# A change to a kernel

A Trainium2 kernel in raw Bass. Each change is traced through the code before it is run; then its result is given, and at the end why.

## The inputs

From the reference program:

~~~python
D_MODEL = 1024
BATCH = 1
SEQ = 512
DEPTH = 2
DEC_BATCH = 1
DEC_SEQ = 32
PAST_LEN = 256
CHUNK = 64
Q_BLOCK = 128
N_MEM = 256
MEM_HEADS = 4
MEM_HEAD = D_MODEL // MEM_HEADS
MEM_SCALE = MEM_HEAD ** -0.5
RG_WIDTH = D_MODEL // 4
RG_BLOCKS = 4
RG_BLOCK = RG_WIDTH // RG_BLOCKS
CONV_W = 4
LRU_C = 8.0
RW_HEADS = 4
RW_HEAD = 64
RW_WIDTH = RW_HEADS * RW_HEAD
RW_DECAY_LORA = 32
RW_A_LORA = 32
RW_G_LORA = 64
RW_IN = 3 * RW_WIDTH + RW_DECAY_LORA + RW_A_LORA + RW_G_LORA
RW_SPLITS = [RW_WIDTH, 2 * RW_WIDTH, 3 * RW_WIDTH, 3 * RW_WIDTH + RW_DECAY_LORA,
             3 * RW_WIDTH + RW_DECAY_LORA + RW_A_LORA]
GN_EPS = 64e-5
L2_EPS = 1e-12
MLA_HEADS = 8
QK_NOPE = 64
QK_ROPE = 32
V_HEAD = 64
Q_LORA = 256
KV_LORA = 128
MLA_IN = Q_LORA + KV_LORA + QK_ROPE
MLA_WIDTH = MLA_HEADS * V_HEAD
MLA_SCALE = (QK_NOPE + QK_ROPE) ** -0.5
ROPE_BASE = 10000.0
MIX_IN = 2 * RG_WIDTH + RW_IN + MLA_IN
MIX_SPLITS = [RG_WIDTH, 2 * RG_WIDTH, 2 * RG_WIDTH + RW_IN]
EPS = 1e-6
~~~

The reference program's inputs, by name, type and shape:

~~~text
x_prompt: float32 [1, 512, 1024]
x_sample: float32 [1, 32, 1024]
state_rg_conv: float32 [2, 1, 3, 256]
state_rg_h: float32 [2, 1, 256]
state_rw_shift: float32 [2, 1, 896]
state_rw_wkv: float32 [2, 1, 4, 64, 64]
cache_mla_ckv: float32 [2, 1, 256, 128]
cache_mla_krope: float32 [2, 1, 256, 32]
cache_mem_k: float32 [2, 1, 256, 4, 256]
cache_mem_v: float32 [2, 1, 256, 4, 256]
mem_prompt: float32 [1, 256, 1024]
norm_mix: float32 [2, 1024]
w_in: float32 [2, 1024, 1824]
rg_conv_w: float32 [2, 4, 256]
rg_conv_b: float32 [2, 256]
rg_wa: float32 [2, 4, 64, 64]
rg_ba: float32 [2, 256]
rg_wx: float32 [2, 4, 64, 64]
rg_bx: float32 [2, 256]
rg_lambda: float32 [2, 256]
rw_mu: float32 [2, 896]
rw_w0: float32 [2, 256]
rw_w2: float32 [2, 32, 256]
rw_a0: float32 [2, 256]
rw_a2: float32 [2, 32, 256]
rw_g2: float32 [2, 64, 256]
rw_k_k: float32 [2, 256]
rw_k_a: float32 [2, 256]
rw_r_k: float32 [2, 4, 64]
rw_gn_w: float32 [2, 256]
rw_gn_b: float32 [2, 256]
mla_q_norm: float32 [2, 256]
mla_kv_norm: float32 [2, 128]
mla_w_uq: float32 [2, 256, 8, 96]
mla_w_uk: float32 [2, 128, 8, 64]
mla_w_uv: float32 [2, 128, 8, 64]
w_out: float32 [2, 1024, 1024]
norm_mem: float32 [2, 1024]
norm_mem_kv: float32 [2, 1024]
mem_w_q: float32 [2, 1024, 4, 256]
mem_w_k: float32 [2, 1024, 4, 256]
mem_w_v: float32 [2, 1024, 4, 256]
mem_w_o: float32 [2, 4, 256, 1024]
norm_ffn: float32 [2, 1024]
ffn_w1: float32 [2, 1024, 4096]
ffn_w2: float32 [2, 4096, 1024]
norm_final: float32 [1024]
~~~

## The kernel

This version passes the check below. Parts that the changes do not touch are left out, as marked.

~~~python
import numpy as np
import concourse.bass as bass
from concourse import mybir
from contextlib import ExitStack
DEPTH, SEQ, DEC, PAST, D = 2, 512, 32, 256, 1024
T = SEQ + DEC
HALF = T // 2
KT = D // 128
MEM, MHEADS = 256, 4
RG_COLS, CONV = 2, 4
RGW = (CONV - 1) + SEQ + (CONV - 1) + DEC
XCW = RGW - (CONV - 1)
XH = XCW // 2 + 1
RWT = 7
RWW = 1 + SEQ + 1 + DEC
CH = 64
GRP = 128
NG = SEQ // GRP + 1
FR = SEQ + CH
NCH = FR // CH
HEADS, NOPE, ROPE = 8, 64, 32
QKD = NOPE + ROPE
BLOCKS = SEQ // 128
MKD = QKD + BLOCKS
KEYS = T + PAST
MLA_SCALE = float(QKD) ** -0.5
MEM_SCALE = 256.0 ** -0.5
FF = 32
EPS, GN_EPS, L2_EPS = 1e-6, 64e-5, 1e-12
EXP_HALF = float(np.exp(-0.5))
GELU_C = float(np.sqrt(2.0 / np.pi))
NEG = -1e30
VEC = {}
# ... lines 34 to 40 left out
NV = _n
LW = {}
# ... lines 43 to 47 left out
NLW = _n
CST = {}
# ... lines 50 to 54 left out
NCST = _n
N_IN = 15
STREAM = [(st, i) for st, n in (("in", N_IN), ("out", 8), ("mk", 8), ("mv", 8), ("mq", 8), ("mo", 8)) for i in range(n)]
for _g in (0, 1, 2, 3, 4):
    if _g < 4:
        STREAM += [("f1", 8 * _g + i) for i in range(8)]
    if _g > 0:
        STREAM += [("f2", 8 * (_g - 1) + i) for i in range(8)]
NT = len(STREAM)
TILE = {t: i for i, t in enumerate(STREAM)}
RING = 3
SPLIT = 3
EVAC_ENGINE = {st: "act" if st in ("mk", "mv") else "dve" for st, _ in STREAM}
EVACUATED = [t for t in STREAM if t[0] != "mv" or t[1] % 2]
EVAC_PER_LAYER = {e: sum(EVAC_ENGINE[t[0]] == e for t in EVACUATED) for e in ("act", "dve")}
RUNS = [(0, N_IN), (N_IN, NT + N_IN), (NT + N_IN, 2 * NT)]
def evac_value(layer, tile):
    eng = EVAC_ENGINE[STREAM[tile][0]]
    return eng, layer * EVAC_PER_LAYER[eng] + sum(
        EVAC_ENGINE[t[0]] == eng and t in EVACUATED for t in STREAM[:tile + 1])
OUTS = [("y_out", (128, 8, T)), ("last_out", (DEPTH, 128, 30)), ("wkv_out", (DEPTH, 128, 2, 2, 64)),
        ("ckv_out", (DEPTH, 128, T)), ("kr_out", (DEPTH, ROPE, T)),
        ("memk_out", (DEPTH, 128, 8, MEM)), ("memv_out", (DEPTH, 128, 2, D))]
UNITS = [(h, b) for h in range(HEADS) for b in range(5)]
PIECES = [(0, 256), (256, 512), (512, T)]
USES = [("v", j) for j in range(5)] + [("p", 3), ("p", 4), ("v", 5), ("v", 6), ("p", 0), ("p", 1), ("p", 2)]
for _u, (_h, _b) in enumerate(UNITS):
# ... lines 82 to 84 left out
MUNITS = [(h, b) for h in range(MHEADS) for b in range(5)]
MEM_STEPS = [("", 0)] * 18
# ... lines 87 to 90 left out
def chunks_of(g):
    return (0, 1) if g < NG - 1 else (0,)
# ... lines 93 to 105 left out
LEVELS = 6
REC_SLOTS = _rec_steps()
REC_STEPS = [step for slot in REC_SLOTS for step in slot]
ATT_STEPS = 3 + 2 * len(UNITS) + 1
PER_LAYER = {
# ... lines 111 to 115 left out
    "kk_rstd": 1, "rk_ready": 1, "rk_sum": 2, "bonus": 2,
    "decay_cum": 1, "decay_exp": 1, "factors": 1,
    "tok_T": NG, "tok_out": NG, "score_l": NG, "score_l_out": NG, "score_m": NG, "score_m_out": NG,
    "cross": (LEVELS - 1) * NG, "cross_out": (LEVELS - 1) * NG, "merge": LEVELS * NG, "merge_out": LEVELS * NG,
    "mv": NG, "mv_out": NG, "solve": NG, "solve_out": NG, "blocks": NG, "blocks_out": NG,
    "state_mm": NCH, "state_out": NCH, "y_out": NCH,
    "gn_sum": 4, "gn_mean": 1, "gn_sq": 1, "gn_rstd": 1, "g_out": 1, "rw_y": 1,
    "lat_sq": 1, "lat_sum": 1, "lat_rstd": 1, "cq_n": 1, "ckv_n": 1, "kr_ready": 1,
    "v_mm": 7, "v_out": 7, "q_mm": 3 * HEADS, "q_read": 3 * HEADS, "nope_out": 3 * HEADS, "q_out": 3 * HEADS, "k_mm": 2 * HEADS,
    "k_out": 2 * HEADS,
    "a_score": 40, "a_max": 40, "a_exp": 40, "a_norm": 40, "a_T": 40, "a_T_out": 40, "a_pv": 40, "a_o": 40,
    "m_score": 20, "m_max": 20, "m_exp": 20, "m_norm": 20, "m_T": 20, "m_T_out": 20, "m_pv": 16, "m_o": 16,
    "mem_scaled": 1, "mem_hi": 1, "memn": 1, "hid_sq": 32, "hid_hi": 32, "hid_lo": 32,
}
def build(nc, wall, lw_d, vec_d, cst_d, x_d, mem_d, mks_d, mvs_d, outs):
    F32, F32R = mybir.dt.float32, mybir.dt.float32r
    ALU = mybir.AluOpType
    ACT = mybir.ActivationFunctionType
    AX = mybir.AxisListType.X
    ctx = ExitStack()
    with ctx:
        base = nc.sbuf_base + -nc.sbuf_base % 32
        def place(name, col, shape, dtype):
            return nc.alloc_sbuf_tensor_at(name, shape, dtype, offset=base + 4 * col)
        def sem(name):
            return ctx.enter_context(nc.semaphore(name))
        ARENA = 53200
        col = {}
        def carve(at, limit, **shapes):
            got = []
            for name, shape in shapes.items():
                col[name] = at
                got.append(place(name, at, (128,) + shape, F32)[(slice(None),) * (len(shape) + 1)])
                at += int(np.prod(shape))
                at += -at % 8
            assert at <= limit, (at, limit)
            col["end"] = at
            return got
        xT, hT, ring, lw, vec, derv, cst, rs, stat, last_rows, mrs = carve(
            0, ARENA, xT=(8, T), hT=(8, T), ring=(RING, 8, 128), lw=(NLW,), vec=(DEPTH, NV), derv=(DEPTH, 12),
            cst=(NCST,), rs=(T,), stat=(64,), last_rows=(30,), mrs=(MEM,))
        FIX = col["end"]
        hL = place("hL", col["hT"], [128, 8, T], F32R)
        hH = place("hH", FIX, [128, 8, T], F32R)
        wH = place("wH", FIX + 8 * T, [128, SPLIT, 8, 128], F32R)
        wL = place("wL", FIX + 8 * T + SPLIT * 1024, [128, SPLIT, 8, 128], F32R)
        MIX = FIX + 8 * T + 2 * SPLIT * 1024
        xs, kk, cq, ckv, kr, rg, gate, raw, ell, bneg, aq, ak, aP, aPT = carve(
            MIX, ARENA, xs=(RWT, FR), kk=(2, FR), cq=(2, T), ckv=(T,), kr=(T,), rg=(2, RGW), gate=(2, T),
            raw=(RWT, RWW), ell=(2, FR), bneg=(2, FR), aq=(2, T), ak=(2, KEYS), aP=(2, 512), aPT=(2, 512))
        av, = carve(col["raw"] - 1024, col["ell"] - 2 * T, av=(7, 512))
        bonus, = carve(col["ell"] - 2 * T, col["ell"], bonus=(2, T))
        ra, ru, rln, rix, gx, rh = carve(FIX, MIX, ra=(2, XCW), ru=(2, XCW), rln=(2, XCW), rix=(2, XCW),
                                         gx=(2, T), rh=(2, T))
        lat_sq, lat_r = carve(col["aP"], ARENA, lat_sq=(3, T), lat_r=(2, T))
        xc, = carve(col["ak"], ARENA, xc=(2, XCW))
        afr, bf, kf, be, ke = carve(FIX, MIX, afr=(2, 2, FR), bf=(2, FR), kf=(2, FR), be=(2, FR), ke=(2, FR))
        Lc, le = kf, ke
        one = dict(LG=(4, 128), MG=(4, 128), XX=(2, 4, CH), P=(4, CH))
        ctx0 = carve(col["end"], MIX, **one, TK=(3, 256), BK=(2, 256))
        S, = carve(col["end"], MIX, S=(2, 2, CH))
        assert col["S"] >= col["rh"] + 2 * T
        ctx1 = carve(col["ell"], col["aq"], **{n + "1": v for n, v in one.items()})
        ctx1 += carve(col["rg"], col["gate"] + 64, TK1=(3, 256), decay=(NCH, 2))
        ctx1 += carve(col["kk"], col["cq"], BK1=(2, 256))
        decay = ctx1.pop(5)
        LG, MG, XX, P, TK, BK = ([a, b] for a, b in zip(ctx0, ctx1))
        yrw = hT[:, 2:4, :]
        e1, e2 = hT[:, 4:6, :], hT[:, 6:8, :]
        mem32, = carve(MIX, ARENA, mem32=(8, MEM))
        msq, = carve(col["kk"], col["cq"], msq=(2, MEM))
        memL = place("memL", MIX, [128, 8, MEM], F32R)
        memH = place("memH", MIX + 8 * MEM, [128, 8, MEM], F32R)
        oT, mq, mks, mvs, mkp, mvp, mP, mPT, sq = carve(
            MIX, ARENA, oT=(8, T), mq=(8, T), mks=(8, MEM), mvs=(2, D), mkp=(8, MEM), mvp=(2, D), mP=(3, 256),
            mPT=(2, 2, T), sq=(2, T))
        hid, = carve(MIX, col["sq"], hid=(2, 8, T))
        hidL = place("hidL", MIX, [128, 2, 8, T], F32R)
        hidH = place("hidH", MIX + 16 * T, [128, 2, 8, T], F32R)
        PS = ctx.enter_context(nc.psum_tensor("PS", [128, 8 * 512], F32))
        def C(name, a, b, rows=slice(0, 128)):
            return cst[rows, CST[name] + a:CST[name] + b]
        def V(l, name, i=0):
            return vec[:, l, VEC[name] + i:VEC[name] + i + 1]
        def W(name, a, b, rows=slice(0, 128)):
            return lw[rows, LW[name] + a:LW[name] + b]
        def bc(ap, n):
            return ap.unsqueeze(1).to_broadcast([ap.shape[0], n, ap.shape[-1]])
        def plain(ap):
            return ap.bitcast(F32)
        def pair(ap, n=2):
            return ap.rearrange("p (a b) -> p a b", a=n)
        ident, ones, bones = (C(n, 0, 128) for n in ("ident", "ones", "bones"))
        rows_of = [slice(0, 64), slice(64, 128)]
        rope, swap, chunk_rows = slice(64, 96), slice(96, 128), slice(QKD, MKD)
        C_TINY, C_EPS, C_L2, C_GN, C_ONE = 59, 60, 61, 62, 63
        def K(i):
            return stat[:, i:i + 1]
        def Q(q, n=T):
            return PS[:, q * 1024 + 512 - (n + 1) // 2:q * 1024 + 512 - (n + 1) // 2 + n]
        def bank(i, a=0, b=512):
            return PS[:, i * 512 + a:i * 512 + b]
        def halves_of(m):
            return (m[:, i, :, :].rearrange("p (c t) n -> p c t n", c=2) for i in range(2))
        w_load = [sem(f"w_load{i}") for i in range(RING)]
        pe_done = sem("pe_done")
        w_hi, w_lo = sem("w_hi"), sem("w_lo")
        evac = {"act": sem("evac_act"), "dve": sem("evac_dve")}
        vec_ld, cst_ld, x_ld = sem("vec_ld"), sem("cst_ld"), [sem(f"x_ld{i}") for i in range(4)]
        lw_ld, mem_ld, tokens_ld = sem("lw_ld"), sem("mem_ld"), sem("tokens_ld")
        msq_ready, msq_added, mem_sum, mem_rstd = (sem(n) for n in ("msq_ready", "msq_added", "mem_sum", "mem_rstd"))
        stored = {n: sem("stored_" + n) for n in ("last", "wkv", "latent", "mem", "y")}
        y_ready = sem("y_ready")
        vstep, astep, setup_abs, setup_exp, setup_vec = (
            sem(n) for n in ("vstep", "astep", "setup_abs", "setup_exp", "setup_vec"))
        s = {n: sem(n) for n in PER_LAYER}
        before = dict(sq_ready=8, sq_added=7, rms_sum=1, rms_rstd=1)
        def at(l, name, i=1):
            return before.get(name, 0) + l * PER_LAYER[name] + i
        def tile_no(l, st, i=0):
            return l * NT + TILE[(st, i)]
        def wait_tile(e, l, st, i):
            e.wait_ge(pe_done, tile_no(l, st, i) + 1)
        def wait_evac(e, l, st, i):
            eng, v = evac_value(l, TILE[(st, i)])
            e.wait_ge(evac[eng], v)
        def bank_of(use):
            return 4 + USES.index(use) % 2
        def values(j):
            return av[:, (j + 2) % 7, :]
# ... lines 246 to 259 left out
        def weave(recurrence, attention):
            done = 0
            for i, _ in enumerate(recurrence):
                upto = (i + 1) * ATT_STEPS // len(REC_SLOTS)
                for _ in range(upto - done):
                    next(attention, None)
                done = upto
            for _ in attention:
                pass
        def two_banks(x, a, b, rows=slice(0, 128)):
            return PS[rows, 1024 * x:1024 * x + 1024].rearrange("p (h n) -> p h n", h=2)[:, :, a:b]
        def nth(kind, g, b=0):
            mine = [step for step in REC_STEPS if step[0] == kind]
            return mine.index((kind, g, b)) + 1
        def live(g):
            return slice(0, 64 * len(chunks_of(g)))
        def frames(g, c):
            return slice(GRP * g + CH * c, GRP * g + CH * c + CH)
        def in_turn(*programs):
            left = list(programs)
            while left:
                left = [p for p in left if next(p, "end") != "end"]
        def values_bank(l, i):
            return 6 if i // 2 % 2 else 2 * (tile_no(l, "mv") % 2)
        def split_now(n):
            return any(a + 2 <= n < b for a, b in RUNS)
# ... lines 286 to 288 left out
            def load(n):
                if n >= RING:
                    e.wait_ge(w_lo, n - RING + 1)
                e.dma_start(ring[:, n % RING, :, :].rearrange("p a b -> p (a b)"),
                            wall[n // NT, n % NT]).then_inc(w_load[n % RING], 16)
# ... lines 294 to 306 left out
        def _(e):
            def put(kind, out, src):
                e.dma_start(out, src).then_inc(stored[kind], 16)
            def add_squares(r):
                for k in range(1, 8):
                    e.wait_ge(s["sq_ready"], 8 * r + k + 1)
                    if k > 1:
                        e.wait_ge(s["sq_added"], 7 * r + k - 1)
                    e.tensor_tensor(sq[:, 0, :], sq[:, 0, :], sq[:, 1, :], ALU.add).then_inc(s["sq_added"], 1)
            add_squares(0)
            e.dma_start(lw[:, :], lw_d[0]).then_inc(lw_ld, 16)
            for l in range(DEPTH):
# ... lines 319 to 331 left out
                e.wait_ge(s["rg_done"], at(l, "rg_done"))
                e.tensor_copy(pair(last_rows[:, 26:30]), rh[:, :, SEQ - 1:T:DEC]).then_inc(s["rows_kept"], 1)
                e.wait_ge(s["rows_kept"], at(l, "rows_kept", 2))
                put("last", outs["last_out"][l], last_rows[:, :])
# ... lines 336 to 345 left out
                if l == 0:
                    for k in range(1, 8):
                        e.wait_ge(msq_ready, k + 1)
                        if k > 1:
                            e.wait_ge(msq_added, k - 1)
                        e.tensor_tensor(msq[:, 0, :], msq[:, 0, :], msq[:, 1, :], ALU.add).then_inc(msq_added, 1)
                wait_tile(e, l, "out", 0)
                e.wait_ge(stored["latent"], 32 * (l + 1))
# ... lines 354 to 357 left out
                add_squares(3 * l + 1)
                wait_evac(e, l, "mk", 7)
                put("mem", outs["memk_out"][l], mkp)
                wait_evac(e, l, "mv", 7)
                put("mem", outs["memv_out"][l], mvp)
                add_squares(3 * l + 2)
# ... lines 364 to 367 left out
        def _(e):
            def mm(out, a, b, start=True, stop=True):
                return e.matmul(out, lhsT=a, rhs=b, start=start, stop=stop)
            def halves(out, a, b, start=True, stop=True, n=T):
                h = (n + 1) // 2
                mm(out[:, 0:h], a, b[:, 0:h], start, stop)
                return mm(out[:, h:n], a, b[:, h:n], start, stop)
            def rms(r):
                e.wait_ge(s["sq_added"], 7 * (r + 1))
                halves(Q(2), ones, sq[:, 0, :]).then_inc(s["rms_sum"], 1)
            def three(product, out, a, b, first, last):
                product(out, a[0], b[0], first, False)
                product(out, a[0], b[1], False, False)
                return product(out, a[1], b[0], False, last)
            def dense(*args, **kw):
                for _ in dense_steps(*args, **kw):
                    pass
            def dense_steps(l, st, group=None, h_from=0):
                for i in range(*((0, {"in": N_IN}.get(st, 8)) if group is None else (8 * group, 8 * group + 8))):
                    t = TILE[(st, i)]
                    n = l * NT + t
                    slot = n % SPLIT
                    e.wait_ge(w_lo, n + 1)
                    if n >= 2:
                        eng, v = evac_value((n - 2) // NT, (n - 2) % NT)
                        e.wait_ge(evac[eng], v)
                    if st == "f2" and i % 8 == 0:
                        e.wait_ge(s["hid_lo"], at(l, "hid_lo", i + 8))
                    out = Q(n % 2)
                    if st == "mv":
                        w = [p[:, slot].rearrange("p (a b) n -> p a (b n)", b=2) for p in (wH, wL)]
                        for m in range(2):
                            for k in range(4 * (i % 2), 4 * (i % 2) + 4):
                                last = three(mm, bank(values_bank(l, i) + m, 0, 256),
                                             [p[:, k, 128 * m:128 * m + 128] for p in (memH, memL)],
                                             [p[:, k % 4, :] for p in w], k == 0, k == 7)
                        last.then_inc(pe_done, 1)
                        continue
                    for k in range(8):
                        w = [p[:, slot, k, :] for p in (wH, wL)]
                        if st == "mk":
                            last = three(mm, bank(2 * (n % 2), 0, MEM), w, [p[:, k, :] for p in (memH, memL)],
                                         k == 0, k == 7)
                        elif st == "f2":
                            last = three(halves, out, w, [p[:, i // 8 % 2, k, :] for p in (hidH, hidL)],
                                         k == 0, k == 7)
                        else:
                            if i == 0:
                                e.wait_ge(s["h_ready"], at(l, "h_ready", h_from + k + 1))
                            last = three(halves, out, w, [p[:, k, :] for p in (hH, hL)], k == 0, k == 7)
                        if k == 7:
                            last.then_inc(pe_done, 1)
                        yield
                    if (st, i) == ("in", 0):
                        rms(3 * l)
# ... lines 423 to 427 left out
                    if (st, i) == ("out", 1) and l == 0:
                        e.wait_ge(msq_added, 7)
                        mm(bank(6, 0, MEM), ones, msq[:, 0, :]).then_inc(mem_sum, 1)
                    if (st, i) == ("mk", 3):
                        rms(3 * l + 1)
# ... lines 433 to 435 left out
            for l in range(DEPTH):
# ... lines 437 to 459 left out
                def part(out, a, b, start=True):
                    return e.matmul(out, lhsT=a, rhs=b, start=start, stop=True, skip_group_check=True)
# ... lines 462 to 474 left out
                def quads(g):
                    return [(h, c) for h, c in ((0, 0), (1, 1), (0, 1), (1, 0)) if c in chunks_of(g)]
# ... lines 477 to 490 left out
                def score_m(g):
                    x = g % 2
                    e.wait_ge(s["score_l_out"], at(l, "score_l_out", nth("score_l", g)))
                    for t in range(2):
                        for h, c in quads(g):
                            f = frames(g, c)
                            last = part(bank(2 * x + h, 128 * t, 128 * t + 128)[rows_of[c], :], kf[rows_of[h], t, f],
                                        afr[rows_of[h], :, t, f])
                    last.then_inc(s["score_m"], 1)
                def cross(g, b):
                    x = g % 2
                    e.wait_ge(s["merge_out"], at(l, "merge_out", nth("merge", g, b - 1)))
                    for w in range(4):
                        for c in chunks_of(g):
                            r = rows_of[c]
                            last = part(bank(2 * x + 1, 64 * w, 64 * w + 64)[r, :], LG[x][r, w, 0:64],
                                        XX[x][r, 0, w, :])
                    last.then_inc(s["cross"], 1)
                def merge(g, b):
# ... lines 510 to 527 left out
                    if b == LEVELS - 1:
                        for t in range(2):
                            for h in range(2):
                                for c in chunks_of(g):
                                    r, v = rows_of[c], 2 * t + h
                                    last = part(bank(2 * x + 1, 256 + 64 * v, 320 + 64 * v)[r, :],
                                                MG[x][r, 2 * h + t, 0:64], TK[x][r, 0, 64 * v:64 * v + 64])
                        last.then_inc(s["mv"], 1)
                def solve(g):
                    x = g % 2
                    e.wait_ge(s["merge_out"], at(l, "merge_out", nth("merge", g, LEVELS - 1)))
                    e.wait_ge(s["mv_out"], at(l, "mv_out", nth("solve", g)))
                    for t in range(2):
                        for h in range(2):
                            for c in chunks_of(g):
                                r, v = rows_of[c], 2 * t + h
                                last = part(bank(2 * x, 128 * v, 128 * v + 128)[r, :], XX[x][r, 1, 2 * h + t, :],
                                            TK[x][r, 1:3, 64 * v:64 * v + 64])
                    last.then_inc(s["solve"], 1)
                def blocks(g):
                    x = g % 2
                    e.wait_ge(s["solve_out"], at(l, "solve_out", nth("solve", g)))
                    WY = TK[x][:, 1:3, :].rearrange("p a (b n) -> p (a b) n", b=2)
# ... lines 551 to 761 left out
        def _(e):
            steps = 0
            def act(out, in_, f, **kw):
                return e.activation(out, in_, f, **kw)
            def link(ins):
                nonlocal steps
                steps += 1
                ins.then_inc(astep, 1)
                e.wait_ge(astep, steps)
            def split(n):
                e.wait_ge(w_load[n % RING], 16 * (n // RING + 1))
                if n >= SPLIT:
                    e.wait_ge(pe_done, n - SPLIT + 1)
                act(wH[:, n % SPLIT], ring[:, n % RING], ACT.Copy).then_inc(w_hi, 1)
            def ahead(l, st, i):
                n = tile_no(l, st, i) + 2
                if split_now(n):
                    split(n)
            def square(r, k):
                if k == 0 and r:
                    e.wait_ge(s["rms_sum"], r)
                if k > 1:
                    e.wait_ge(s["sq_added"], 7 * r + k - 1)
                act(sq[:, min(k, 1), :], xT[:, k, :], ACT.Square).then_inc(s["sq_ready"], 1)
            def rstd(r):
                e.wait_ge(s["rms_sum"], r + 1)
                link(act(rs, Q(2), ACT.Ln, scale=1.0 / D, bias=K(C_EPS)))
                act(rs, rs, ACT.Exp, scale=-0.5).then_inc(s["rms_rstd"], 1)
            def scaled_hi(l, gain, k):
                act(hH[:, k, :], xT[:, k, :], ACT.Copy, scale=V(l, gain, k)).then_inc(s["h_hi"], 1)
            def mixed_hi(src, k):
                act(hH[:, k, :], src[:, k, :], ACT.Copy).then_inc(s["h_hi"], 1)
# ... lines 794 to 802 left out
            for l in range(DEPTH):
# ... lines 804 to 854 left out
                def decays():
                    e.wait_ge(s["decay_cum"], at(l, "decay_cum"))
                    act(decay.rearrange("p n t -> p t n"),
                        Lc.rearrange("p t (n i) -> p t n i", i=CH)[:, :, :, CH - 1], ACT.Exp, scale=-1.0)
                    act(ke, le, ACT.Exp)
                    act(afr[:, 0, :, :], afr[:, 0, :, :], ACT.Exp, scale=-1.0)
                    act(bf, Lc, ACT.Exp)
                    act(afr[:, 1, :, :], Lc, ACT.Exp, scale=-1.0).then_inc(s["decay_exp"], 1)
                def tokens_out(g):
                    x, r = g % 2, live(g)
                    e.wait_ge(s["tok_T"], at(l, "tok_T", nth("tokens", g)))
                    act(TK[x][r, 0:2, :], pair(bank(2 * x))[r], ACT.Copy)
                    act(BK[x][r], pair(bank(2 * x + 1))[r], ACT.Copy).then_inc(s["tok_out"], 1)
                def merged_out(g, b):
                    x, r = g % 2, live(g)
                    e.wait_ge(s["merge"], at(l, "merge", nth("merge", g, b)))
                    i = b == LEVELS - 1
                    act(XX[x][r, i:2, :, :].rearrange("p a b n -> p (a b) n"),
                        pair(bank(2 * x, 256 * i, 512), 8 - 4 * i)[r], ACT.Copy).then_inc(s["merge_out"], 1)
                    if i:
                        e.wait_ge(s["mv"], at(l, "mv", nth("solve", g)))
                        act(TK[x][r, 2, :], bank(2 * x + 1, 256, 512)[r, :], ACT.Copy).then_inc(s["mv_out"], 1)
                def solved_out(g):
                    x, r = g % 2, live(g)
                    e.wait_ge(s["solve"], at(l, "solve", nth("solve", g)))
                    act(TK[x][r, 1:3, :], pair(bank(2 * x))[r], ACT.Copy).then_inc(s["solve_out"], 1)
                def recurrence():
                    for slot in REC_SLOTS:
                        for kind, g, b in slot:
                            if kind == "factor" and b == 2:
                                decays()
                            elif kind == "tokens":
                                tokens_out(g)
                            elif kind == "merge":
                                merged_out(g, b)
                            elif kind == "solve":
                                solved_out(g)
                        yield
# ... lines 893 to 906 left out
                def nope_out(n):
                    h, p = n // 5, n % 5
                    if h >= 2:
                        e.wait_ge(s["a_score"], at(l, "a_score", 5 * (h - 1)))
                    e.wait_ge(s["q_mm"], at(l, "q_mm", 3 * h + p + 1))
                    a, b = PIECES[p]
                    act(aq[0:64, h % 2, a:b], bank(bank_of(("p", n)), 0, b - a)[0:64, :],
                        ACT.Copy).then_inc(s["nope_out"], 1)
                def keys_out(n):
                    h = n // 5
                    if h >= 2:
                        e.wait_ge(s["a_score"], at(l, "a_score", 5 * (h - 1)))
                    e.wait_ge(s["k_mm"], at(l, "k_mm", 2 * h + n % 5 - 2))
                    a, b = (0, SEQ) if n % 5 == 3 else (SEQ, KEYS)
                    act(ak[0:64, h % 2, a:b], bank(bank_of(("p", n)), 0, b - a)[0:64, :],
                        ACT.Copy).then_inc(s["k_out"], 1)
                def turned_out(u):
                    h, b = UNITS[u]
                    e.wait_ge(s["a_T"], at(l, "a_T", u + 1))
                    if b < 4:
                        last = act(aPT[:, u % 2, 0:128 * b + 128], bank(6, 0, 128 * b + 128), ACT.Copy)
                    else:
                        act(aPT[0:DEC, u % 2, 0:DEC], bank(6, 0, DEC)[0:DEC, :], ACT.Copy)
                        last = act(pair(aPT[:, u % 2, 128:384])[:, :, 0:DEC],
                                   pair(bank(6, 128, 384))[:, :, 0:DEC], ACT.Copy)
                    last.then_inc(s["a_T_out"], 1)
                def head_out(u):
                    h, b = UNITS[u]
                    n = 128 if b < 4 else DEC
                    e.wait_ge(s["a_pv"], at(l, "a_pv", u + 1))
                    rows = rows_of[h % 2]
                    act(hT[rows, 4 + h // 2, 128 * b:128 * b + n], bank(7, 0, n)[rows, :],
                        ACT.Copy).then_inc(s["a_o"], 1)
                def attention():
                    for p in range(3):
# ... lines 942 to 961 left out
                for kind, j in USES[:9]:
# ... lines 963 to 968 left out
                    e.wait_ge(s["v_mm"], at(l, "v_mm", j + 1))
                    act(values(j)[0:n, :], bank(bank_of(("v", j)))[0:n, :], ACT.Copy).then_inc(s["v_out"], 1)
                e.wait_ge(s["frames_zeroed"], at(l, "frames_zeroed"))
                weave(recurrence(), attention())
# ... lines 973 to 977 left out
                for i in range(8):
# ... lines 979 to 989 left out
                    if i == 5:
                        e.wait_ge(s["mem_scaled"], at(l, "mem_scaled"))
                        act(memH[:, :, :], mem32, ACT.Copy).then_inc(s["mem_hi"], 1)
                    wait_evac(e, l, "out", i)
                    square(3 * l + 1, i)
                for st in ("mk", "mv"):
                    for i in range(8):
                        ahead(l, st, i)
                        if st == "mk":
                            if i == 0:
                                wait_tile(e, l, "out", 7)
                            scaled_hi(l, "g_mem", i)
                        if (st, i) == ("mv", 3):
                            rstd(3 * l + 1)
                        if st == "mv" and i % 2 == 0:
                            continue
                        wait_tile(e, l, st, i)
                        if st == "mk":
                            act(mkp[:, i, :], bank(2 * (tile_no(l, st, i) % 2), 0, 256),
                                ACT.Copy).then_inc(evac["act"], 1)
                        else:
                            o = values_bank(l, i) * 512
                            act(mvp[:, :, 128 * i - 128:128 * i + 128], pair(PS[:, o:o + 1024])[:, :, 0:256],
                                ACT.Copy).then_inc(evac["act"], 1)
                def queries_mem():
                    for i in range(8):
                        for k in range(8):
                            if k == 0:
                                ahead(l, "mq", i)
                            yield
                def attention_mem():
                    for kind, n in MEM_STEPS:
                        if kind == "score":
                            u, m = n, 128 if MUNITS[n][1] < 4 else DEC
                            e.wait_ge(s["m_max"], at(l, "m_max", u + 1))
                            act(mP[0:m, u % 2, :], bank(4 + u % 2, 0, MEM)[0:m, :], ACT.Exp, scale=MEM_SCALE,
                                bias=stat[0:m, 18 + u % 2:19 + u % 2],
                                accum_out=stat[0:m, 20 + u % 2:21 + u % 2]).then_inc(s["m_exp"], 1)
                        elif kind == "turn":
# ... lines 1029 to 1031 left out
                            act(mPT[:, h % 2, :, 128 * b:128 * b + m], pair(bank(6, 0, 256))[:, :, 0:m],
                                ACT.Copy).then_inc(s["m_T_out"], 1)
                        elif kind == "weigh":
                            a, b = ((0, SEQ), (SEQ, T))[n % 2]
                            e.wait_ge(s["m_pv"], at(l, "m_pv", n + 1))
                            act(oT[:, n // 2, a:b], bank(7, 0, b - a), ACT.Copy).then_inc(s["m_o"], 1)
                        yield
                in_turn(queries_mem(), attention_mem())
# ... lines 1040 to 1052 left out
                for g in range(5):
                    if g < 4:
                        for i in range(8 * g, 8 * g + 8):
                            ahead(l, "f1", i)
                            if i == 0:
                                rstd(3 * l + 2)
                            e.wait_ge(s["hid_sq"], at(l, "hid_sq", i + 1))
                            act(hidH[:, g % 2, i % 8, :], hid[:, g % 2, i % 8, :], ACT.Copy)\
                                .then_inc(s["hid_hi"], 1)
                    if g:
                        for i in range(8 * g - 8, 8 * g):
# ... lines 1064 to 1071 left out
        def _(e):
            steps = 0
            def link(ins):
                nonlocal steps
                steps += 1
                ins.then_inc(vstep, 1)
                e.wait_ge(vstep, steps)
            tt, stt, ts = e.tensor_tensor, e.scalar_tensor_tensor, e.tensor_scalar
            def split(n):
                e.wait_ge(w_hi, n + 1)
                tt(wL[:, n % SPLIT], ring[:, n % RING], plain(wH[:, n % SPLIT]), ALU.subtract).then_inc(w_lo, 1)
            def ahead(l, st, i):
                n = tile_no(l, st, i) + 2
                if split_now(n):
                    split(n)
            def scaled_lo(l, h_from, gain, k):
                e.wait_ge(s["h_hi"], at(l, "h_hi", h_from + k + 1))
                stt(hL[:, k, :], xT[:, k, :], V(l, gain, k), plain(hH[:, k, :]), ALU.mult, ALU.subtract)\
                    .then_inc(s["h_ready"], 1)
            def mixed_lo(l, h_from, src, k):
                e.wait_ge(s["h_hi"], at(l, "h_hi", h_from + k + 1))
                tt(hL[:, k, :], src[:, k, :], plain(hH[:, k, :]), ALU.subtract).then_inc(s["h_ready"], 1)
            def take_tile(l, st, i):
                wait_tile(e, l, st, i)
                return Q(tile_no(l, st, i) % 2)
            def residual(l, st, i):
                ps = take_tile(l, st, i)
                k = i % 8
                if i >= 8:
                    wait_evac(e, l, st, i - 8)
                tt(xT[:, k, :], ps, xT[:, k, :], ALU.add).then_inc(evac["dve"], 1)
            for c, v in ((C_TINY, 1e-37), (C_EPS, EPS), (C_L2, L2_EPS), (C_GN, GN_EPS), (C_ONE, 1.0)):
                e.memset(K(c), v)
# ... lines 1105 to 1127 left out
            for l in range(DEPTH):
# ... lines 1129 to 1134 left out
                for i in range(N_IN):
# ... lines 1136 to 1139 left out
                    if i < RWT:
                        tt(raw[:, i, 1:1 + SEQ], ps[:, 0:SEQ], rs[:, 0:SEQ], ALU.mult)
                        tt(raw[:, i, 2 + SEQ:RWW], ps[:, SEQ:T], rs[:, SEQ:T], ALU.mult).then_inc(evac["dve"], 1)
                        wait_evac(e, l, "in", i)
                        tt(xs[:, i, 0:SEQ], raw[:, i, 0:SEQ], raw[:, i, 1:1 + SEQ], ALU.subtract)
# ... lines 1145 to 1156 left out
                    elif i < 9:
                        tt(cq[:, i - 7, :], ps, rs, ALU.mult).then_inc(evac["dve"], 1)
                    elif i == 9:
                        tt(ckv, ps, rs, ALU.mult).then_inc(evac["dve"], 1)
# ... lines 1161 to 1223 left out
                def decay_sums(i):
                    if i == 0:
                        for t in range(2):
                            ins = e.tensor_tensor_scan(Lc[:, t, :], C("reset", 0, FR), ell[:, t, :], 0.0, ALU.mult,
                                                       ALU.add)
                        link(ins)
                        return
                    tt(afr[:, 0, :, :], Lc, ell, ALU.subtract)
                    by_chunk = lambda m: m.rearrange("p t (n i) -> p (t n) i", i=CH)
                    end = by_chunk(Lc)[:, :, CH - 1:CH].to_broadcast([128, 2 * NCH, CH])
                    tt(by_chunk(le), by_chunk(Lc), end, ALU.subtract).then_inc(s["decay_cum"], 1)
                def factors(i):
                    if i == 2:
                        e.wait_ge(s["decay_exp"], at(l, "decay_exp"))
                        tt(be, bneg, ke, ALU.mult)
                        tt(ke, xs[:, 2:4, :], ke, ALU.mult)
                        tt(afr[:, 0, :, :], kk, afr[:, 0, :, :], ALU.mult)
                        return
                    tt(kf, xs[:, 2:4, :], bf, ALU.mult)
                    tt(bf, bneg, bf, ALU.mult)
                    tt(afr[:, 1, :, :], xs[:, 0:2, :], afr[:, 1, :, :], ALU.mult).then_inc(s["factors"], 1)
                def score_l_out(g):
                    x, r = g % 2, live(g)
                    e.wait_ge(s["score_l"], at(l, "score_l", nth("score_l", g)))
                    tt(pair(LG[x].rearrange("p a n -> p (a n)"))[r], two_banks(x, 0, 256, r),
                       bc(C("mask2", 0, 256, r), 2)[:, :, :], ALU.mult)
                    tt(pair(P[x].rearrange("p a n -> p (a n)"))[r], two_banks(x, 256, 384, r),
                       bc(C("lev", 0, 128, r), 2), ALU.mult).then_inc(s["score_l_out"], 1)
                def score_m_out(g):
                    x, r = g % 2, live(g)
                    e.wait_ge(s["score_m"], at(l, "score_m", nth("score_m", g)))
                    tt(pair(MG[x].rearrange("p a n -> p (a n)"))[r], two_banks(x, 0, 256, r),
                       bc(C("mask2", 0, 256, r), 2), ALU.mult).then_inc(s["score_m_out"], 1)
                def cross_out(g, b):
                    x, r = g % 2, live(g)
                    e.wait_ge(s["cross"], at(l, "cross", nth("cross", g, b)))
                    tt(P[x][r], pair(bank(2 * x + 1, 0, 256), 4)[r], bc(C("lev", CH * b + CH, CH * b + 2 * CH, r), 4),
                       ALU.mult).then_inc(s["cross_out"], 1)
                def diagonals(g):
                    x = g % 2
                    e.wait_ge(s["solve"], at(l, "solve", nth("solve", g)))
                    n = len(chunks_of(g))
                    d = decay[:, 2 * g:2 * g + n, :].rearrange("p c t -> p (c t)")
                    link(tt(P[x][:, 0:2 * n, :], bc(C("id64", 0, CH), 2 * n),
                            d.unsqueeze(2).to_broadcast([128, 2 * n, CH]), ALU.mult))
                def blocks_out(g):
                    x, n = g % 2, len(chunks_of(g))
                    e.wait_ge(s["blocks"], at(l, "blocks", nth("blocks", g)))
                    AD, rp = halves_of(XX[x])
                    tt(XX[x][:, 0, 0:2 * n, :].rearrange("p (c t) n -> p c (t n)", t=2), two_banks(x, 0, 128)[:, 0:n, :],
                       P[x][:, 0:2 * n, :].rearrange("p (c t) n -> p c (t n)", t=2), ALU.add)
                    for c in chunks_of(g):
                        ins = tt(rp[:, c, :, :], pair(bank(2 * x + c, 256, 384)), afr[:, 1, :, frames(g, c)], ALU.add)
                    ins.then_inc(s["blocks_out"], 1)
                def states_out(g, c):
                    x, n = g % 2, 2 * g + c
                    e.wait_ge(s["state_mm"], at(l, "state_mm", n + 1))
                    m = min(CH, T - CH * n)
                    e.tensor_copy(S[:, (n + 1) % 2, :, :], pair(bank(2 * x + c, 128, 256))).then_inc(s["state_out"], 1)
                    e.tensor_copy(yrw[:, :, CH * n:CH * n + m], pair(bank(2 * x + c, 384, 512))[:, :, 0:m])\
                        .then_inc(s["y_out"], 1)
# ... lines 1285 to 1322 left out
                def queries_out(n):
                    h, p = n // 5, n % 5
                    if h >= 2:
                        e.wait_ge(s["a_score"], at(l, "a_score", 5 * (h - 1)))
                    i = 3 * h + p + 1
                    e.wait_ge(s["q_mm"], at(l, "q_mm", i))
                    a, b = PIECES[p]
                    q, ps = aq[:, h % 2, a:b], bank(bank_of(("p", n)), 0, b - a)
                    tt(q[rope, :], ps[rope, :], C("cos", a, b, rope), ALU.mult)
                    tt(rs[rope, a:b], ps[swap, :], C("sin", a, b, swap), ALU.mult).then_inc(s["q_read"], 1)
                    e.wait_ge(s["q_read"], at(l, "q_read", i))
                    tt(q[rope, :], q[rope, :], rs[rope, a:b], ALU.add).then_inc(s["q_out"], 1)
                def maximum(u, name, n, nk, scale, scores):
                    e.wait_ge(s[name + "_score"], at(l, name + "_score", u + 1))
                    link(e.reduce_max(stat[0:n, 16 + u % 2:17 + u % 2], bank(scores, 0, nk)[0:n, :], AX))
                    ts(stat[0:n, 18 + u % 2:19 + u % 2], stat[0:n, 16 + u % 2:17 + u % 2], -scale, None,
                       ALU.mult).then_inc(s[name + "_max"], 1)
                def normalise(u, name, p, n, nk):
                    e.wait_ge(s[name + "_exp"], at(l, name + "_exp", u + 1))
                    r = stat[0:n, 22 + u % 2:23 + u % 2]
                    link(e.reciprocal(r, stat[0:n, 20 + u % 2:21 + u % 2]))
                    m = p[0:n, u % 2, 0:nk]
                    ts(m, m, r, None, ALU.mult).then_inc(s[name + "_norm"], 1)
                def size(b):
                    return (128, 128 * b + 128) if b < 4 else (DEC, KEYS - SEQ)
# ... lines 1348 to 1368 left out
                for i in range(8):
                    ahead(l, "out", i)
                    if i == 4:
                        e.wait_ge(mem_rstd, 1)
                        e.wait_ge(tokens_ld, 16 * (l + 1))
                        for k in range(8):
                            ins = stt(mem32[:, k, :], mem32[:, k, :], V(l, "g_memkv", k), mrs, ALU.mult, ALU.mult)
                        ins.then_inc(s["mem_scaled"], 1)
                    if i == 6:
                        e.wait_ge(s["mem_hi"], at(l, "mem_hi"))
                        tt(memL[:, :, :], mem32, plain(memH[:, :, :]), ALU.subtract).then_inc(s["memn"], 1)
                    residual(l, "out", i)
                for st in ("mk", "mv"):
                    for i in range(8):
                        ahead(l, st, i)
                        if st == "mk":
                            scaled_lo(l, 16, "g_mem", i)
                e.wait_ge(s["rms_rstd"], 3 * l + 2)
                def queries_mem():
                    for i in range(8):
                        for k in range(8):
                            if k == 0:
                                ahead(l, "mq", i)
                            if k == 7:
                                ps = take_tile(l, "mq", i)
                                tt(mq[:, i, :], ps, rs, ALU.mult).then_inc(evac["dve"], 1)
                            yield
                def attention_mem():
                    for kind, n in MEM_STEPS:
                        m = 128 if MUNITS[n][1] < 4 else DEC
                        if kind == "score":
                            maximum(n, "m", m, MEM, MEM_SCALE, 4 + n % 2)
                        elif kind == "turn":
                            normalise(n, "m", mP, m, MEM)
                        yield
# ... lines 1404 to 1411 left out
                e.wait_ge(stored["mem"], 32 * (l + 1))
                def hid_lo(i):
                    e.wait_ge(s["hid_hi"], at(l, "hid_hi", i + 1))
                    g, k = i // 8 % 2, i % 8
                    tt(hidL[:, g, k, :], hid[:, g, k, :], plain(hidH[:, g, k, :]), ALU.subtract)\
                        .then_inc(s["hid_lo"], 1)
                for g in range(5):
                    if g < 4:
                        for i in range(8 * g, 8 * g + 8):
# ... lines 1421 to 1425 left out
                            ps, m = take_tile(l, "f1", i), hid[:, g % 2, i % 8, :]
                            tt(m, ps, rs, ALU.mult).then_inc(evac["dve"], 1)
                            wait_evac(e, l, "f1", i)
                            stt(m, m, 0.0, m, ALU.max, ALU.mult).then_inc(s["hid_sq"], 1)
                            if i:
                                hid_lo(i - 1)
# ... lines 1432 to 1444 left out
_VECTORS = {"g_mix": "norm_mix", "g_mem": "norm_mem", "g_memkv": "norm_mem_kv", "g_ffn": "norm_ffn",
# ... lines 1446 to 1452 left out
    def put(name, a, rows=slice(0, 128)):
        c[rows, CST[name]:CST[name] + a.shape[1]] = a
# ... lines 1455 to 1481 left out
def kernel(**inputs):
# ... lines 1483 to 1486 left out
    L = DEPTH
    def rows(m):
        return np.moveaxis(m.reshape((-1, 128) + m.shape[1:]), 0, 1)
# ... lines 1490 to 1496 left out
    def put(name, at, m, r=slice(0, 128)):
        lw[:, r, LW[name] + at:LW[name] + at + m.shape[-1]] = m
# ... lines 1499 to 1512 left out
    st = a["state_rw_wkv"][:, 0].transpose(0, 1, 3, 2)
# ... lines 1514 to 1549 left out
    ins = [nc.dram_tensor(k, v.shape, F32, kind="ExternalInput").ap() for k, v in arrays.items()]
    outs = {k: nc.dram_tensor(k, shape, F32, kind="ExternalOutput").ap() for k, shape in OUTS}
# ... lines 1552 to 1555 left out
    last = o["last_out"]
# ... lines 1557 to 1565 left out
    mk = o["memk_out"].transpose(0, 3, 2, 1).reshape(L, 1, MEM, 4, 256)
    mv = o["memv_out"].transpose(0, 2, 1, 3).reshape(L, 1, MEM, 4, 256)
# ... lines 1568 to 1571 left out
~~~

## The check

Each version is built for the chip and then run in the instruction-level simulator with its race detector on. The run must end, and the outputs must be finite and agree with the reference within bounds. A version can fail by a data race, a semaphore race, a deadlock, NaN or inf, wrong values, a read of memory that it has not written, or a refusal by the build. The simulator fills memory that was never written with NaN and refuses most reads of bytes that still belong to an earlier tile.

## Change 1, to the kernel above

~~~diff
--- before.py
+++ after.py
@@ -64,9 +64,9 @@
 TILE = {t: i for i, t in enumerate(STREAM)}
 RING = 3
 SPLIT = 3
-EVAC_ENGINE = {st: "act" if st in ("mk", "mv") else "dve" for st, _ in STREAM}
+EVAC_ENGINE = {st: "dve" for st, _ in STREAM}
 EVACUATED = [t for t in STREAM if t[0] != "mv" or t[1] % 2]
-EVAC_PER_LAYER = {e: sum(EVAC_ENGINE[t[0]] == e for t in EVACUATED) for e in ("act", "dve")}
+EVAC_PER_LAYER = {e: sum(EVAC_ENGINE[t[0]] == e for t in EVACUATED) for e in ("dve",)}
 RUNS = [(0, N_IN), (N_IN, NT + N_IN), (NT + N_IN, 2 * NT)]
 def evac_value(layer, tile):
     eng = EVAC_ENGINE[STREAM[tile][0]]
@@ -125,7 +125,7 @@
     "k_out": 2 * HEADS,
     "a_score": 40, "a_max": 40, "a_exp": 40, "a_norm": 40, "a_T": 40, "a_T_out": 40, "a_pv": 40, "a_o": 40,
     "m_score": 20, "m_max": 20, "m_exp": 20, "m_norm": 20, "m_T": 20, "m_T_out": 20, "m_pv": 16, "m_o": 16,
-    "mem_scaled": 1, "mem_hi": 1, "memn": 1, "hid_sq": 32, "hid_hi": 32, "hid_lo": 32,
+    "mem_scaled": 1, "mem_hi": 1, "memn": 1, "mem_part": 12, "hid_sq": 32, "hid_hi": 32, "hid_lo": 32,
 }
 def build(nc, wall, lw_d, vec_d, cst_d, x_d, mem_d, mks_d, mvs_d, outs):
     F32, F32R = mybir.dt.float32, mybir.dt.float32r
@@ -159,6 +159,7 @@
         hH = place("hH", FIX, [128, 8, T], F32R)
         wH = place("wH", FIX + 8 * T, [128, SPLIT, 8, 128], F32R)
         wL = place("wL", FIX + 8 * T + SPLIT * 1024, [128, SPLIT, 8, 128], F32R)
+        wHL = place("wHL", FIX + 8 * T, [128, 2, SPLIT, 8, 128], F32R)
         MIX = FIX + 8 * T + 2 * SPLIT * 1024
         xs, kk, cq, ckv, kr, rg, gate, raw, ell, bneg, aq, ak, aP, aPT = carve(
             MIX, ARENA, xs=(RWT, FR), kk=(2, FR), cq=(2, T), ckv=(T,), kr=(T,), rg=(2, RGW), gate=(2, T),
@@ -186,6 +187,7 @@
         msq, = carve(col["kk"], col["cq"], msq=(2, MEM))
         memL = place("memL", MIX, [128, 8, MEM], F32R)
         memH = place("memH", MIX + 8 * MEM, [128, 8, MEM], F32R)
+        memLH = place("memLH", MIX, [128, 2, 8, MEM], F32R)
         oT, mq, mks, mvs, mkp, mvp, mP, mPT, sq = carve(
             MIX, ARENA, oT=(8, T), mq=(8, T), mks=(8, MEM), mvs=(2, D), mkp=(8, MEM), mvp=(2, D), mP=(3, 256),
             mPT=(2, 2, T), sq=(2, T))
@@ -220,7 +222,7 @@
         w_load = [sem(f"w_load{i}") for i in range(RING)]
         pe_done = sem("pe_done")
         w_hi, w_lo = sem("w_hi"), sem("w_lo")
-        evac = {"act": sem("evac_act"), "dve": sem("evac_dve")}
+        evac = {"dve": sem("evac_dve")}
         vec_ld, cst_ld, x_ld = sem("vec_ld"), sem("cst_ld"), [sem(f"x_ld{i}") for i in range(4)]
         lw_ld, mem_ld, tokens_ld = sem("lw_ld"), sem("mem_ld"), sem("tokens_ld")
         msq_ready, msq_added, mem_sum, mem_rstd = (sem(n) for n in ("msq_ready", "msq_added", "mem_sum", "mem_rstd"))
@@ -395,19 +397,20 @@
                         e.wait_ge(s["hid_lo"], at(l, "hid_lo", i + 8))
                     out = Q(n % 2)
                     if st == "mv":
-                        w = [p[:, slot].rearrange("p (a b) n -> p a (b n)", b=2) for p in (wH, wL)]
+                        w = wHL[:, :, slot].rearrange("p s (a b) n -> p s a (b n)", b=2)
                         for m in range(2):
+                            o = bank(values_bank(l, i) + m)
                             for k in range(4 * (i % 2), 4 * (i % 2) + 4):
-                                last = three(mm, bank(values_bank(l, i) + m, 0, 256),
-                                             [p[:, k, 128 * m:128 * m + 128] for p in (memH, memL)],
-                                             [p[:, k % 4, :] for p in w], k == 0, k == 7)
+                                hi, lo = (p[:, k, 128 * m:128 * m + 128] for p in (memH, memL))
+                                mm(pair(o), hi, w[:, :, k % 4, :], k == 0, False)
+                                last = mm(o[:, 0:256], lo, w[:, 0, k % 4, :], False, k == 7)
                         last.then_inc(pe_done, 1)
                         continue
                     for k in range(8):
                         w = [p[:, slot, k, :] for p in (wH, wL)]
                         if st == "mk":
-                            last = three(mm, bank(2 * (n % 2), 0, MEM), w, [p[:, k, :] for p in (memH, memL)],
-                                         k == 0, k == 7)
+                            mm(pair(bank(2 * (n % 2))), w[0], memLH[:, :, k, :], k == 0, False)
+                            last = mm(bank(2 * (n % 2), 0, MEM), w[1], memH[:, k, :], False, k == 7)
                         elif st == "f2":
                             last = three(halves, out, w, [p[:, i // 8 % 2, k, :] for p in (hidH, hidL)],
                                          k == 0, k == 7)
@@ -1006,11 +1009,11 @@
                         wait_tile(e, l, st, i)
                         if st == "mk":
                             act(mkp[:, i, :], bank(2 * (tile_no(l, st, i) % 2), 0, 256),
-                                ACT.Copy).then_inc(evac["act"], 1)
+                                ACT.Copy).then_inc(s["mem_part"], 1)
                         else:
                             o = values_bank(l, i) * 512
                             act(mvp[:, :, 128 * i - 128:128 * i + 128], pair(PS[:, o:o + 1024])[:, :, 0:256],
-                                ACT.Copy).then_inc(evac["act"], 1)
+                                ACT.Copy).then_inc(s["mem_part"], 1)
                 def queries_mem():
                     for i in range(8):
                         for k in range(8):
@@ -1383,6 +1386,13 @@
                         ahead(l, st, i)
                         if st == "mk":
                             scaled_lo(l, 16, "g_mem", i)
+                            e.wait_ge(s["mem_part"], at(l, "mem_part", i + 1))
+                            tt(mkp[:, i, :], bank(2 * (tile_no(l, "mk", i) % 2), MEM, 2 * MEM), mkp[:, i, :], ALU.add).then_inc(evac["dve"], 1)
+                        elif i % 2:
+                            e.wait_ge(s["mem_part"], at(l, "mem_part", 9 + i // 2))
+                            o = values_bank(l, i) * 512
+                            m = mvp[:, :, 128 * i - 128:128 * i + 128]
+                            tt(m, pair(PS[:, o:o + 1024])[:, :, 256:512], m, ALU.add).then_inc(evac["dve"], 1)
                 e.wait_ge(s["rms_rstd"], 3 * l + 2)
                 def queries_mem():
                     for i in range(8):
~~~

### Trace

1. The diff in order.
 - `EVAC_ENGINE` maps every stream to "dve", and `EVAC_PER_LAYER` and `evac` lose "act".
 - `PER_LAYER` gains `mem_part` (12).
 - `wHL` is a second name over wH and wL; `memLH` is one over memL and memH.
 - The mv matmuls write 512 columns of a bank with two instructions per k instead of three; mk does likewise.
 - The ACT copies of mk and mv increment `mem_part` instead of an evac semaphore.
 - DVE gains adds of bank columns 256:512 into mkp and mvp, each incrementing evac["dve"].

2. Evac counting. EVACUATED drops mv 0, 2, 4 and 6. NT is 15 + 5*8 + 64 = 119, so a layer has 115 DVE increments: in 15, out 8, mk 8, mv 4, mq 8, mo 8, f1 32, f2 32. The new adds sit between `residual(l, "out", i)` and the mq evacuations, which is stream order. Values for mk are 24..31 and for mv odd tiles 32..35. Only DVE increments this counter, and the DVE queue is strict FIFO, so one value names one evacuation. Any direct use of `evac["act"]` outside the diff would lie in unprinted lines. The printed waits go through `evac_value`, which follows the map.

3. `mem_part`. ACT increments it at mk 0..7 (1..8), then at mv 1, 3, 5 and 7 (9..12). DVE waits `i + 1` for mk and `9 + i // 2` for mv: i=1 gives 9, i=3 gives 10, i=7 gives 12. Layer 1 adds 12. These agree, with one incrementing engine.

4. Aliases. wH is at FIX + 8T and wL is SPLIT*1024 columns later; `wHL` [2, SPLIT, 8, 128] has s stride 3*1024. So s=0 is wH and s=1 is wL. memL is at MIX and memH at MIX + 8*256; in `memLH` index 0 is memL and index 1 memH. All are F32R. Nothing is written under the new names. The bytes are written as F32R through `act(wH…)`, `tt(wL…)`, `act(memH…)` and `tt(memL…)`. Is the order there? `e.wait_ge(w_lo, n + 1)` covers both weight parts, since DVE's split itself waits `w_hi`. For memory, `memn` comes after `mem_hi`. PE's wait on it is not printed, but the old mk matmuls read the same two buffers from the first tile. The new names move no first read earlier than the old first tile; whether the builder tracks F32R by name cannot be read here.

5. mk arithmetic. First matmul: lhsT wH, rhs memLH[:, :, k, :], [128, 2, 256], into `pair(bank)`, 512 fp32, exactly one bank. Columns 0:256 get wH·memL and 256:512 get wH·memH. The second adds wL·memH into 0:256. The sum of the halves is the old three products. At k=0 the first has start, which clears the bank's bits and then sets all 512 columns; the second has start False and finds its bits set, so it adds. By the Trainium skill's PSUM page, a matmul without first_mm accumulates where the bit is set, and last_mm has no observable effect. Columns 256:512 never see a stop flag, which therefore changes no value.

6. mv arithmetic. `wHL[:, :, slot]` is [128, 2, 8, 128]; the rearrangement gives [128, 2, 4, 256]. `w[:, :, k % 4, :]` is [128, 2, 256]. hi times (wH, wL) fills 0:256 and 256:512, and lo times wH adds into 0:256. Tile 0 uses k 0..3 with start at k=0; tile 1 uses k 4..7 with stop at 7. Both use the same bank for each m, and m=0 and m=1 have separate banks, so no start erases another group. Could a group check refuse a stop over half of the started columns? These calls use `mm`, without skip_group_check. The start and the stop share one 2 KiB zero region. The unseen check may track something narrower, and that remains as doubt.

7. Banks against reuse. In layer 0, mk tiles are n=23..30, using banks 2, 0, 2, …, 0. mk 2 (n=25) waits evac of n=23, now the DVE add, which follows the ACT copy through `mem_part`. So both readers have finished before PE writes bank 2, and ACT and DVE never read it together. mv 0 (n=31, banks 2 and 3) waits evac of n=29, mk 6, the last user of bank 2. mv 2 (n=33) uses banks 6 and 7. mv 4 (n=35) waits on n=33, whose value is that of mv 1: banks 2 and 3 are free. mv 6 waits on n=35, giving mv 3, which frees 6 and 7. mq 0 (n=39, Q(1), banks 2 and 3) waits on n=37, giving mv 5; mq 1 waits for mv 7. Layer 1 starts mv at n=150, with banks 0 and 1 in that role.

8. Does a cycle arise, now that DVE waits on ACT here? DVE mk i first splits tile i+2, then does scaled_lo(i), then waits for ACT copy i. ACT splits i+2 and scales hH i before that copy. PE mk i needs split i, issued two iterations earlier by both engines, and evac of i-2. ACT's split of i+2 needs pe_done through tile i-1. Every edge goes to an earlier item. At mv 3, ACT runs `rstd(3 * l + 1)`; its `rms` sits on PE after mk 3, and its squares were issued in the out loop. PE mv 3 waits for the mv 1 add, which needs only PE mv 1 and ACT copy 1. At i=7, `ahead` reaches the next stream's tile 1, as before. This step closes on that ordering.

9. DVE operands. `tt(mkp, PSUM, mkp)` has one PSUM input and one SBUF input, all fp32 with 256 elements. The mv add has [128, 2, 256] for all three. The output equals its second input exactly, element for element; the ACT write is finished through `mem_part`. No DVE neighbour produces its inputs.

10. Stores and readers. Pool's `wait_evac(e, l, "mk", 7)` and `"mv", 7` now mean DVE values 31 and 35, after each add, so the DMA sees complete sums. The attention readers' waits are partly left out; PE's mq 1 wait already carries mv 7, since the evac counter is monotonic.

11. Weighing. Counts, banks, arithmetic and order all agree. The riskiest access is DVE's read of columns 256:512 with an in-place add to mkp, closed by `e.wait_ge(s["mem_part"], at(l, "mem_part", i + 1))`. Remaining doubt is a check on groups or on F32R aliases. The forecast is that it passes.

Verdict before the run: it passes the check (chance of passing: 80 in 100).

### Result

The version read memory that it had not written, or went out of bounds.

~~~text
RuntimeError: Attempt to read data for sbuf tensor memLH_113 (id: 70) accessed memory that's potentially conflicting with
  - memL_111 (line 139, 
~~~

## Trying a fix

The message refuses a read through `memLH_113` (id 70), because its bytes may conflict with `memL_111`; 139 stands on memL's line, and the text is cut after it. The added line `memLH = place("memLH", MIX, ...)` allocates a second tensor over bytes that `tt(memL[:, :, :], ...)` and `act(memH[:, :, :], ...)` fill under other names. Nothing is written as memLH, so mk's first matmul, reading `memLH[:, :, k, :]`, finds bytes belonging to memL. Waiting cannot change that owner. `wHL` has the same slip over wH and wL, and would show at mv's matmuls. A repair must give writers and readers one tensor. Making the old names views of the joined tensors keeps addresses and the two-part matmuls; copying would need space and more ordering.

~~~diff
--- before.py
+++ after.py
@@ -158,7 +158,6 @@
         hL = place("hL", col["hT"], [128, 8, T], F32R)
         hH = place("hH", FIX, [128, 8, T], F32R)
-        wH = place("wH", FIX + 8 * T, [128, SPLIT, 8, 128], F32R)
-        wL = place("wL", FIX + 8 * T + SPLIT * 1024, [128, SPLIT, 8, 128], F32R)
         wHL = place("wHL", FIX + 8 * T, [128, 2, SPLIT, 8, 128], F32R)
+        wH, wL = wHL[:, 0, :, :, :], wHL[:, 1, :, :, :]
         MIX = FIX + 8 * T + 2 * SPLIT * 1024
         xs, kk, cq, ckv, kr, rg, gate, raw, ell, bneg, aq, ak, aP, aPT = carve(
@@ -186,7 +185,6 @@
         mem32, = carve(MIX, ARENA, mem32=(8, MEM))
         msq, = carve(col["kk"], col["cq"], msq=(2, MEM))
-        memL = place("memL", MIX, [128, 8, MEM], F32R)
-        memH = place("memH", MIX + 8 * MEM, [128, 8, MEM], F32R)
         memLH = place("memLH", MIX, [128, 2, 8, MEM], F32R)
+        memL, memH = memLH[:, 0, :, :], memLH[:, 1, :, :]
         oT, mq, mks, mvs, mkp, mvp, mP, mPT, sq = carve(
             MIX, ARENA, oT=(8, T), mq=(8, T), mks=(8, MEM), mvs=(2, D), mkp=(8, MEM), mvp=(2, D), mP=(3, 256),
~~~

Every split write and every matmul read now goes through `memLH` or `wHL`, at the same addresses as before, so the owner of the bytes matches. `mem32` still shares the lower half of memLH; writing memH touches only the upper half, as partial writes of hidL over hid already do. Left are a group check on the half-bank stop and a race detector that might widen the strided `wHL[:, :, slot]` read. Both look less likely than a pass. Chance of passing: 80 in 100.

The patched version passed the check.

The run confirms that one placement each for `memLH` and `wHL` satisfies the check, though not on a chip; the wHL hunk was not tested alone. Addresses, instructions and waits stay the same, so the patch only quiets the check. No overlap or part of the change is given up. The forecast's "every matmul read" is false: others use `[p[:, k, :] for p in (hH, hL)]`. No further printed place needs mending.

## Why change 1 failed

The rule comes from the task's check: most reads are refused when their bytes still belong to another placed tensor. Ownership goes by the tensor that `place` made, not by address.

In the passing kernel the mk and mv matmuls read `wH`, `wL`, `memH` and `memL`, the names under which the split writes were made.

A chip would read the same bytes, so only the checker objects. The repair satisfies ownership tracking and changes no data.

The trace in hindsight. Step 4 went wrong. It recorded "Nothing is written under the new names", which is the fault, then left it with "whether the builder tracks F32R by name cannot be read here". The check's text warned of such a refusal, and the message settles that the tracking goes by the placed tensor. The step assumed that equal addresses suffice, and argued that the old mk matmuls read the same buffers, but those read them through the written names.

The printed code also showed the safe form: `Lc, le = kf, ke` shares a tensor by a Python name, and `plain(ap)` reinterprets through the same tensor.

Step 11 named the wrong riskiest access, choosing the PSUM add over the `memLH` read. The counts, bank reuse and ordering in steps 2, 3, 7 and 8 hold. The group-check doubt of step 6 did not materialise: the patched version keeps those matmuls.

To carry over. When a change places a second tensor over live bytes in this kind of raw kernel, check that each read uses the placement the bytes were written under; a combined view should be sliced from one placement, since equal addresses do not satisfy this checker.
